# A change to a kernel

A Trainium2 kernel in raw Bass. Each change is traced through the code before it is run; then its result is given, and at the end why.

## The inputs

From the reference program:

~~~python
D_MODEL = 1024
BATCH = 1
SEQ = 256
DEPTH = 2
N_MIXERS = 2
D_FF = 2816
HG_HEADS = 8
HG_KEY = D_MODEL // HG_HEADS
HG_VAL = D_MODEL // HG_HEADS
HG_CHUNK = 64
FOX_HEADS = 16
FOX_HEAD_DIM = D_MODEL // FOX_HEADS
Q_BLOCK = 128
N_HG_LAYERS = (DEPTH + 1) // 2
N_FOX_LAYERS = DEPTH // 2
EPS = 1e-6
MASK_VALUE = -1e30
MIN_GATE = 1e-30
DEPTH_2 = 1
CHUNK = 64
SB_HEADS = 8
SB_HEAD_DIM = 64
SB_WIDTH = SB_HEADS * SB_HEAD_DIM
DA_HEADS = 4
DA_HEAD_DIM = 64
DA_V_DIM = 2 * DA_HEAD_DIM
DA_QK_WIDTH = DA_HEADS * 2 * DA_HEAD_DIM
DA_V_WIDTH = DA_HEADS * DA_V_DIM
N_SUB = 3
NEG = -1e30
IN_SIZES = (SB_WIDTH, SB_WIDTH, SB_WIDTH, DA_QK_WIDTH, DA_QK_WIDTH, DA_V_WIDTH, D_MODEL, D_MODEL)
IN_WIDTH = sum(IN_SIZES)
IN_SPLITS = tuple(int(v) for v in np.cumsum(IN_SIZES)[:-1])
_drawn_inputs = setup_inputs
def setup_inputs(seed=0):
    out = dict(first_inputs(seed))
    for name, value in second_inputs(seed + 1).items():
        if name != "x":
            out[name + "_2"] = value
    return out
def setup_inputs(seed=0):
    import zlib
    import numpy as np
    out = dict(_drawn_inputs(seed))
    spreads = {}
    factors = {'fox_q_norm_g': 7.245,
     'fox_k_norm_g': 8.0,
     'b_ada_2': 4.715,
     'da_lambda_q1_2': 40.574,
     'da_lambda_k1_2': 64.0,
     'da_lambda_q2_2': 2.96,
     'da_subln_2': 12.908}
    for name, (base, spread) in spreads.items():
        noise = np.random.default_rng([zlib.crc32(name.encode()), seed]).standard_normal(out[name].shape)
        drawn = base * np.exp(spread * noise) if base else spread * noise
        out[name] = __import__('jax').numpy.asarray(drawn.astype(out[name].dtype))
    for name, factor in factors.items():
        out[name] = (out[name] * factor).astype(out[name].dtype)
    return out
~~~

## The kernel

This version passes the check below. Parts that the changes do not touch are left out, as marked.

~~~python
import math
from contextlib import ExitStack
import numpy as np
import concourse.bass as bass
import concourse.mybir as mybir
from concourse.alu_op_type import AluOpType as ALU
F32 = mybir.dt.float32
F32R = mybir.dt.float32r
U8 = mybir.dt.uint8
ACT = mybir.ActivationFunctionType
AX_X = mybir.AxisListType.X
P = 128
T = 256
TILES = T // P
D = 1024
KD = D // P
F = 2816
FC = 256
NF = F // FC
COLS = 512
# ... lines 21 to 24 left out
HG_H = 8
# ... lines 26 to 39 left out
TM_IN = 5120
UP_BANK, HT_BANK, SMALL_BANK = 4, 6, 7
# ... lines 42 to 71 left out
    def __init__(self, kind, chunks, filled, seen, name, turned=None, norm=None):
        self.kind, self.chunks, self.filled = kind, chunks, tuple(filled)
        self.ffn, self.kept = seen["ffn"], seen["kept"]
        self.result = seen["result"]
        self.name, self.turned, self.norm = name, turned, norm
def plan():
    filled, stages = [0] * SLOTS, []
# ... lines 79 to 90 left out
        if kind in ("ffn", "out"):
# ... lines 92 to 108 left out
        self.engine, self.sem, self.n = engine, sem, 0
# ... lines 110 to 119 left out
def build(nc, a, out):
# ... lines 121 to 123 left out
    with ctx:
# ... lines 125 to 152 left out
        ps = ctx.enter_context(nc.psum_tensor("ps", [P, 8, COLS], F32))
# ... lines 154 to 182 left out
        xn = region(0, TILES, D)
# ... lines 184 to 199 left out
        def hg_kept(c, t):
            to, at = (hg_z, hg_qrow, hg_v)[c // 2], COLS * (c % 2)
            return to[:, t, at:at + COLS]
# ... lines 203 to 214 left out
        fx_qk = [region(2048 * half, TILES, D) for half in range(2)]
# ... lines 216 to 221 left out
        tm_p = region(0, TILES, TM_IN)
# ... lines 223 to 248 left out
        actT_hi_ready, actT_ready = sem("actT_hi_ready"), sem("actT_ready")
# ... lines 250 to 254 left out
        proj0_done = sem("proj0_done")
        kept0, kept1 = sem("kept0"), sem("kept1")
# ... lines 257 to 298 left out
        def acc(half, t):
            return ps[:, HALF * t + half, :]
# ... lines 301 to 303 left out
        def result_done(engine, st, t):
            if t == 0:
                engine.wait_ge(result0_done, st.result + 1)
            else:
                engine.wait_ge(split_used[3], st.filled[3] + (2 if st.kind == "ffn" else 1))
# ... lines 309 to 312 left out
        following = {id(st): nxt for st, nxt in zip(stages, stages[1:] + [None])}
# ... lines 314 to 317 left out
        def _(sp):
# ... lines 319 to 349 left out
            for st in stages:
                if st.kind == "ffn":
# ... lines 352 to 361 left out
                    down_weights(st, NF - 1, 3, 1)
                elif st.kind == "branch":
# ... lines 364 to 370 left out
                else:
# ... lines 372 to 375 left out
                    elif st.chunks > 2:
# ... lines 377 to 383 left out
        def _(pool):
# ... lines 385 to 387 left out
            pool.wait_ge(hT_turned, NF + 1)
# ... lines 389 to 428 left out
        def _(pe):
# ... lines 430 to 433 left out
            def turn_tile(st, src, t):
                pe.wait_ge(src_ready, 2 * st.turned + t + 1)
                for k in range(KD):
                    last = nc.tensor.transpose(ps[:, 2 * t + k // 4, (k % 4) * P:(k % 4 + 1) * P],
                                               src[:, t, k * P:(k + 1) * P], ident)
                    if k % 4 == 3:
                        last.then_inc(turned, 1)
            def turn_next(st, t):
                nxt = following[id(st)]
                if nxt is not None and nxt.norm is not None:
                    turn_tile(nxt, xn, t)
            def tile_product(st, to, b, t, between=None):
                tok = slice(t * P, (t + 1) * P)
                for k in range(KD):
                    s, w = 2 * b + k // 4, slice((k % 4) * COLS, (k % 4 + 1) * COLS)
                    if k == KD - 2 and between is not None:
                        between()
                    if k % 4 == 0:
                        pe.wait_ge(actT_ready, 4 * st.turned + 2 * t + k // 4 + 1)
                        pe.wait_ge(lo_ready[s], st.filled[s] + 1)
                    last = three(to, actT_hi[:, k, tok], actT_lo[:, k, tok], w_hi[:, s, w], w_lo[:, s, w],
                                 k == 0, k == KD - 1)
                    if k % 4 == 3 and t == TILES - 1:
                        last.then_inc(split_used[s], 1)
                return last
            def rounded_first(st, to, t, between=None):
                tok = slice(t * P, (t + 1) * P)
                for s in range(2):
                    pe.wait_ge(actT_hi_ready, 4 * st.turned + 2 * t + s + 1)
                    pe.wait_ge(lo_ready[s], st.filled[s] + 1)
                    for kk in range(4):
                        k, w = 4 * s + kk, slice(kk * COLS, (kk + 1) * COLS)
# ... lines 466 to 471 stand in the diff
                    for kk in range(4):
                        k, w = 4 * s + kk, slice(kk * COLS, (kk + 1) * COLS)
                        last = nc.tensor.matmul(to, actT_lo[:, k, tok], w_hi[:, s, w], start=False, stop=k == KD - 1,
                                                skip_group_check=True)
                    if t == TILES - 1:
# ... lines 477 to 488 stand in the diff
                if st.norm >= 6:
                    if st.norm == 7:
# ... lines 491 to 497 left out
            def ffn(st):
                filled, n = st.filled, st.ffn * NF
                def up(c, s):
                    slot, fills = (1, filled[1] + c) if s else first_slot(st, c)
                    pe.wait_ge(lo_ready[slot], fills + 1)
                    for t in range(TILES):
                        if s == 0:
                            pe.wait_ge(hidden_ready, 2 * (n + c) - 1 + t)
                        for kk in range(4):
# ... lines 507 to 509 left out
                            last = three(ps[:, UP_BANK + t, :], actT_hi[:, k, tok], actT_lo[:, k, tok],
# ... lines 511 to 527 left out
                def down(c, start):
                    pe.wait_ge(hT_ready, st.ffn * (NF - 1) + c + 1)
# ... lines 530 to 534 left out
                def down_half(s, f, t, start=False, stop=False, hi=hT_hi, lo=hT_lo, at=0):
                    tok = slice((t - at) * P, (t - at + 1) * P)
                    for half in range(HALF):
                        w = slice(f * D + half * COLS, f * D + (half + 1) * COLS)
                        last = three(acc(half, t), hi[:, f, tok], lo[:, f, tok], w_hi[:, s, w], w_lo[:, s, w], start, stop)
# ... lines 540 to 542 left out
                first_chunk(st, [ps[:, UP_BANK + t, :] for t in range(TILES)], up0_done)
# ... lines 544 to 551 left out
                with pe.Fori(2, NF - 1) as c:
                    up(c, 0)
                    turn_hidden(c - 1)
                    up(c, 1)
                    down(c - 1, False)
# ... lines 557 to 562 stand in the diff
                pe.wait_ge(lo_ready[3], filled[3] + 2)
                for t in range(TILES):
                    for f in range(2):
                        last = down_half(2, f, t)
                    if t == 0:
                        turn_hidden_tile(NF - 1, 1)
                    else:
# ... lines 570 to 579 stand in the diff
                filled = st.filled
                if not (isinstance(i, int) and i == 0):
                    pe.wait_ge(kept0, st.kept + 2 * i + b - 1)
                    pe.wait_ge(kept1, st.kept + 2 * i + b - 1)
                for s in (2 * b, 2 * b + 1):
                    pe.wait_ge(lo_ready[s], filled[s] + i + 1)
                    for t in range(TILES):
                        tok = slice(t * P, (t + 1) * P)
                        for kk in range(4):
                            k = 4 * (s % 2) + kk
                            w = slice(kk * COLS, (kk + 1) * COLS)
                            last = three(acc(b, t), actT_hi[:, k, tok], actT_lo[:, k, tok],
                                         w_hi[:, s, w], w_lo[:, s, w], k == 0, k == KD - 1)
                        if s % 2 and t == 0:
                            last.then_inc(proj0_done, 1)
                    last.then_inc(split_used[s], 1)
            def out_proj(st, src):
                tile_product(st, acc(0, 0), 0, 0, lambda: turn_tile(st, src, 1))
                tile_product(st, acc(1, 0), 1, 0).then_inc(result0_done, 1)
                tile_product(st, acc(0, 1), 0, 1)
                turn_next(st, 0)
                tile_product(st, acc(1, 1), 1, 1)
# ... lines 602 to 617 left out
            def hgrn(st):
                def turn(src, kind):
                    for t in range(TILES):
                        for h in range(HG_H):
                            last = nc.tensor.transpose(ps[:, 4 + 2 * t + h // 4, (h % 4) * P:(h % 4 + 1) * P],
                                                       src[:, t, h * P:(h + 1) * P], ident)
                            if h % 4 == 3:
                                last.then_inc(hg_turned, 1)
                def unit(c, t, between=None):
                    i, b = c // 2, c % 2
                    tok = slice(t * P, (t + 1) * P)
                    pe.wait_ge((kept0, kept1)[t], st.kept + c - 1)
                    for s in (2 * b, 2 * b + 1):
                        pe.wait_ge(lo_ready[s], st.filled[s] + i + 1)
                        if s % 2 and between is not None:
                            between()
                        for kk in range(4):
                            k, w = 4 * (s % 2) + kk, slice(kk * COLS, (kk + 1) * COLS)
                            last = three(acc(b, t), actT_hi[:, k, tok], actT_lo[:, k, tok],
# ... lines 637 to 639 left out
                    if t == 0:
                        last.then_inc(proj0_done if c < st.chunks - 2 else gates0_done, 1)
                def tile(r, t, h):
                    return r[:, t, h * P:(h + 1) * P]
                def score(n):
# ... lines 645 to 647 left out
                    for t in range(TILES):
# ... lines 649 to 651 left out
                        elif n:
# ... lines 653 to 663 left out
                def score_cross():
                    pe.wait_ge(hg_upd, 4 * 6 + 2)
                    pe.wait_ge(kept0, st.kept + st.chunks - 2)
                    pe.wait_ge(kept1, st.kept + st.chunks - 2)
# ... lines 668 to 671 left out
                def weigh(t):
# ... lines 673 to 675 left out
                    for h in range(HG_H):
                        to = ps[:, 4 + 2 * t + h // 4, (h % 4) * P:(h % 4 + 1) * P]
                        v = [hg_v[:, k, h * P:(h + 1) * P] for k in range(TILES)]
                        last = nc.tensor.matmul(to, hg_sc[:, t, h, :], v[t], start=True, stop=t == 0)
                        if t:
                            last = nc.tensor.matmul(to, hg_cross[:, h, :], v[0], start=False, stop=True)
                    last.then_inc(hg_out, 1)
                first_chunk(st, [acc(0, t) for t in range(TILES)], proj0_done)
                chunk(st, 0, 1)
                chunk(st, 1, 0)
                pe.wait_ge(kept0, st.kept + 2)
                pe.wait_ge(kept1, st.kept + 2)
                turn(hg_z, 0)
                chunk(st, 1, 1)
                pe.wait_ge(kept0, st.kept + 4)
                pe.wait_ge(kept1, st.kept + 4)
# ... lines 692 to 712 left out
                unit(7, 1, lambda: turn_tile(by_name["hg_out"], hg_o, 0))
            def fox(st):
                def wait_bank(c, t):
                    if c < st.chunks - 2:
                        pe.wait_ge((kept0, kept1)[t], st.kept + (3 + 2 * (c - 4)) if t == 0 else st.kept + c)
                    else:
                        pe.wait_ge((kept0, kept1)[t], st.kept + st.chunks - 2)
                        if c == st.chunks - 1:
                            pe.wait_ge(fx_gate, t + 1)
                def unit(c, t, between=None):
# ... lines 723 to 725 left out
                    for s in (2 * b, 2 * b + 1):
                        pe.wait_ge(lo_ready[s], st.filled[s] + i + 1)
                        if s % 2 and between is not None:
                            between()
# ... lines 730 to 735 left out
                    if t == 0:
                        last.then_inc(proj0_done if c < st.chunks - 2 else gates0_done, 1)
# ... lines 738 to 749 left out
                def turn(half, banks):
                    for t in range(TILES):
                        pe.wait_ge(fx_normed, 2 * half + t + 1)
                    for n, bank in enumerate(banks):
                        if bank == 5:
                            pe.wait_ge(fx_negc_ready, 3)
                        for kk in range(2):
                            for t in range(TILES):
                                at = COLS * (1 - n // 2) + (2 * (n % 2) + kk) * P
                                last = nc.tensor.transpose(ps[:, bank, kk * T + t * P:kk * T + (t + 1) * P],
                                                           fx_qk[half][:, t, at:at + P], ident)
                        last.then_inc(fx_turned, 1)
                def score(g):
                    first = (4, 1)[g % 2]
                    if g == 1:
                        pe.wait_ge(kept0, st.kept + 4)
                        pe.wait_ge(kept1, st.kept + 4)
                    elif g:
# ... lines 768 to 795 left out
                def weigh(g):
                    pe.wait_ge(fx_pT_act, g + 1)
                    pe.wait_ge(fx_pT_dve, g + 1)
                    pe.wait_ge(kept0, st.kept + 5 + g // 2)
                    pe.wait_ge(kept1, st.kept + 5 + g // 2)
                    pT = fx_s[g % 2]
                    for hh in range(4):
# ... lines 803 to 805 left out
                        to = [ps[:, (4, 1)[g % 2], t * T + hh * FOX_D:t * T + (hh + 1) * FOX_D] for t in range(TILES)]
                        nc.tensor.matmul(to[0], b[0], v[0], start=True, stop=True, skip_group_check=True)
                        nc.tensor.matmul(to[1], b[1], v[0], start=True, stop=False, skip_group_check=True)
                        last = nc.tensor.matmul(to[1], b[2], v[1], start=False, stop=True, skip_group_check=True)
                    last.then_inc(fx_pv, 1)
                first_chunk(st, [acc(0, t) for t in range(TILES)], proj0_done)
                chunk(st, 0, 1)
                after_second_chunk(st)
                forget_gates()
                chunk(st, 1, 0)
                spread_gates()
                turn(0, (6, 7, 4, 5))
                chunk(st, 1, 1)
# ... lines 819 to 825 left out
                pe.wait_ge(kept1, st.kept + 5)
# ... lines 827 to 841 left out
                unit(7, 1, lambda: turn_tile(by_name["fox_out"], fx_v, 0))
            def token_mixer(st):
                mix = following[id(st)]
                def unit(c, t):
                    i, b = c // 2, c % 2
                    tok = slice(t * P, (t + 1) * P)
                    if c > 2:
                        pe.wait_ge((kept0, kept1)[t], st.kept + c)
# ... lines 850 to 857 left out
                    if t == 0:
                        last.then_inc(proj0_done, 1)
                def turn(at, first):
                    for k in range(4):
                        for t in range(TILES):
                            last = nc.tensor.transpose(ps[:, first + k // 2, (k % 2) * T + t * P:(k % 2) * T + (t + 1) * P],
                                                       tm_p[:, t, at + k * P:at + (k + 1) * P], ident)
                    last.then_inc(tm_turned, 1)
                def wait_kept(c):
                    pe.wait_ge(kept0, st.kept + c)
                    pe.wait_ge(kept1, st.kept + c)
                def sb_scores(j):
# ... lines 870 to 872 left out
                    elif j >= 2:
# ... lines 874 to 892 left out
                def sb_weigh(j):
# ... lines 894 to 897 left out
                    for hh in range(2):
                        h = 2 * j + hh
                        v = [tm_p[:, k, 1024 + h * SB_D:1024 + (h + 1) * SB_D] for k in range(TILES)]
# ... lines 901 to 905 left out
                def da_scores(h):
# ... lines 907 to 909 left out
                    elif h >= 2:
# ... lines 911 to 925 left out
                def da_weigh(h):
# ... lines 927 to 931 left out
                    v = [tm_p[:, k, 2560 + h * DA_V:2560 + (h + 1) * DA_V] for k in range(TILES)]
# ... lines 933 to 943 left out
                def branch_unit(n, half, t, between=None):
# ... lines 945 to 948 left out
                    else:
                        pe.wait_ge((kept0, kept1)[at], st.kept + st.chunks)
# ... lines 951 to 953 left out
                    for kk in range(4):
# ... lines 955 to 957 left out
                        if kk == 2 and between is not None:
                            between()
                        last = three(ps[:, 6 + at % 2, :], actT_hi[:, k, tok], actT_lo[:, k, tok],
                                     w_hi[:, s, w], w_lo[:, s, w], kk == 0, kk == 3)
                    if t:
                        last.then_inc(split_used[s], 1)
                    else:
                        last.then_inc(branch_half, 1)
                first_chunk(st, [acc(0, t) for t in range(TILES)], proj0_done)
                after_first_chunk(st)
                pe.wait_ge(lam_one, 1)
                nc.tensor.matmul(ps[:, 5, 0:1], C["ones"][0:1, :], lam_one_col, start=True, stop=True).then_inc(lam_wide, 1)
                chunk(st, 0, 1)
                after_second_chunk(st)
                unit(2, 0)
                wait_kept(2)
                pe.wait_ge(lam_ready, 1)
                turn(0, 4)
# ... lines 976 to 1025 left out
                branch_unit(1, 1, 1, lambda: turn_tile(by_name["tm_out"], tm_p[:, :, 3072:4096], 0))
# ... lines 1027 to 1033 left out
            for st in stages:
                if st.norm == 0:
                    turn_tile(st, xn, 0)
                if st.kind == "ffn":
                    ffn(st)
                elif st.name == "hg_in":
                    hgrn(st)
                elif st.name == "fox_in":
                    fox(st)
                elif st.name == "tm_in":
                    token_mixer(st)
                elif st.kind == "out":
                    out_proj(st, {"hg_out": hg_o, "fox_out": fx_v, "tm_out": tm_p[:, :, 3072:4096]}[st.name])
        @block.scalar
        def _(act):
            step = InOrder(act, act_step)
            def split_hi(s, n):
                act.wait_ge(raw_loaded[s], 32 * (n + 1))
                if positive(n):
                    act.wait_ge(split_used[s], n)
                nc.scalar.copy(w_hi[:, s, :], raw[:, s, :]).then_inc(hi_ready[s], 1)
            def turn(st, b):
                act.wait_ge(turned, 4 * st.turned + b + 1)
                src, ks, tok = turned_bank(b)
                if st.name == "hg_out":
                    last = nc.scalar.activation(actT_hi[:, ks, tok], src, ACT.Copy, scale=hg_g_col)
                elif st.norm is None:
                    last = nc.scalar.copy(actT_hi[:, ks, tok], src)
                else:
                    for kk in range(4):
                        k = ks.start + kk
                        if st.norm < 6:
                            last = nc.scalar.activation(actT_hi[:, k, tok], src[:, kk, :], ACT.Copy,
                                                        scale=norm_cols[:, st.norm * KD + k:st.norm * KD + k + 1])
                        else:
                            i = st.norm - 6
                            if b == kk == 0:
                                act.wait_ge(mod_ready, i + 1)
                            last = nc.scalar.activation(actT_hi[:, k, tok], src[:, kk, :], ACT.Identity,
                                                        bias=modc[:, i, 0, k:k + 1], scale=mod_scale[:, i, k:k + 1])
                last.then_inc(actT_hi_ready, 1)
            def norm(st, t):
                n = st.norm
                if n:
                    act.wait_ge(x_ready, 2 * (n - 1) + t + 1)
                else:
                    act.wait_ge(x_loaded[t], 16)
                nc.scalar.activation(junk[:, t, :], x[:, t, :], ACT.Square, accum_out=n_ss[:, t:t + 1]).then_inc(squares, 1)
                act.wait_ge(squares, 2 * n + t + 1)
                nc.scalar.activation(n_std[:, t:t + 1], n_ss[:, t:t + 1], ACT.Sqrt, bias=eps_col, scale=1.0 / D).then_inc(stds, 1)
            def post(st, t):
                i = st.result - 6
# ... lines 1086 to 1095 left out
            def second_chunk(st):
                if st.kind == "ffn":
                    split_hi(3, st.filled[3])
            def after_ffn(st, nxt):
                post(st, 0)
                if nxt is None:
                    post(st, 1)
                    return
# ... lines 1104 to 1114 stand in the diff
                        post(st, t)
                    norm(nxt, t)
                    for b in range(2):
                        if t == 0:
                            split_hi(b, nxt.filled[b])
                        elif b == 0:
                            second_chunk(nxt)
                        turn(nxt, 2 * t + b)
            def wide(st):
                if st.norm >= 6:
                    act.wait_ge(gate_wide, st.norm - 6 + 1)
                    act.wait_ge(ada_summed, ADA_N * 3)
                    nc.scalar.copy(gate_row.rearrange("p (h n) -> p h n", h=HALF), ps[:, HT_BANK:HT_BANK + 2, :])\
                        .then_inc(gate_row_ready, 1)
            def ffn(st):
                filled, n = st.filled, st.ffn * NF
# ... lines 1131 to 1139 stand in the diff
                wide(st)
                split_hi(1, filled[1] + 1)
                if st.norm == 0:
                    vectors()
                with act.Fori(1, NF - 1) as c:
                    split_hi(2, filled[2] + c - 1)
                    turned_hi(c - 1)
                    split_hi(0, filled[0] + c)
                    silu(c)
                    split_hi(1, filled[1] + c + 1)
# ... lines 1150 to 1156 stand in the diff
                        act.wait_ge(result0_done, st.result + 1)
# ... lines 1158 to 1166 stand in the diff
            def hgrn(st):
                def weights(c):
                    for s in (2 * (c % 2), 2 * (c % 2) + 1):
                        split_hi(s, st.filled[s] + c // 2)
                def keep(c):
                    act.wait_ge(proj0_done, st.kept + c + 1)
                    nc.scalar.copy(hg_kept(c, 0), acc(c % 2, 0)).then_inc(kept0, 1)
                def gate(c, t):
                    b = c % 2
                    if t == 0:
                        act.wait_ge(gates0_done, b + 1)
                    else:
                        act.wait_ge(split_used[2 * b + 1], st.filled[2 * b + 1] + st.chunks // 2)
                    nc.scalar.activation(hg_g[:, t, b * COLS:(b + 1) * COLS], acc(b, t), ACT.Silu).then_inc(hg_gate, 1)
                nxt = following[id(st)]
# ... lines 1182 to 1205 left out
                split_hi(0, nxt.filled[0])
                split_hi(1, nxt.filled[1])
# ... lines 1208 to 1220 left out
                split_hi(2, nxt.filled[2])
                split_hi(3, nxt.filled[3])
                turn(nxt, 2)
                turn(nxt, 3)
            def fox(st):
                def weights(c):
                    for s in (2 * (c % 2), 2 * (c % 2) + 1):
                        split_hi(s, st.filled[s] + c // 2)
                def keep(c):
                    act.wait_ge(proj0_done, st.kept + c + 1)
                    if c < 4:
                        to, got = fx_qk[c // 2][:, 0, COLS * (c % 2):COLS * (c % 2 + 1)], acc(c % 2, 0)
                    else:
                        to, got = fx_v[:, 0, COLS * (c % 2):COLS * (c % 2 + 1)], ps[:, 0, :]
                    nc.scalar.copy(to, got).then_inc(kept0, 1)
                def gate(c, t):
                    b = c % 2
# ... lines 1238 to 1242 left out
                def squared(half):
                    for t in range(TILES):
                        if t:
                            act.wait_ge(kept1, st.kept + 2 * half + 2)
                        else:
                            act.wait_ge(kept0, st.kept + 2 * half + 2)
                            if half:
                                act.wait_ge(fx_mean, 2)
                        nc.scalar.activation(fx_sq[:, t, :], fx_qk[half][:, t, :], ACT.Square).then_inc(fx_squared, 1)
# ... lines 1252 to 1255 left out
                def queries(half, banks):
                    for n, bank in enumerate(banks):
# ... lines 1258 to 1270 left out
                def turned_p(g):
                    act.wait_ge(fx_pT, g + 1)
                    nc.scalar.copy(fx_s[g % 2][:, 0:COLS], ps[:, (4, 1)[g % 2], :]).then_inc(fx_pT_act, 1)
                nxt = following[id(st)]
# ... lines 1275 to 1306 left out
                split_hi(0, nxt.filled[0])
                split_hi(1, nxt.filled[1])
# ... lines 1309 to 1313 left out
                split_hi(2, nxt.filled[2])
                split_hi(3, nxt.filled[3])
                turn(nxt, 2)
                turn(nxt, 3)
            def token_mixer(st):
                mix = following[id(st)]
                nxt = following[id(mix)]
                def weights(c):
                    for s in (2 * (c % 2), 2 * (c % 2) + 1):
                        split_hi(s, st.filled[s] + c // 2)
                def keep(c):
                    act.wait_ge(proj0_done, st.kept + c + 1)
                    nc.scalar.copy(tm_p[:, 0, c * COLS:(c + 1) * COLS], acc(c, 0) if c < 2 else ps[:, 6, :]).then_inc(kept0, 1)
                def queries(n, first, to):
                    act.wait_ge(tm_turned, n)
                    nc.scalar.mul(to.rearrange("p (b k) t -> p b (k t)", b=2), ps[:, first:first + 2, :], SB_D ** -0.5)\
                        .then_inc(tm_q_ready, 1)
                def softplus(j):
# ... lines 1332 to 1344 left out
                def keep_ya():
                    for b in range(2):
                        act.wait_ge(sb_y, 2 * b + 2)
                        nc.scalar.copy(ya_raw[:, 2 * b:2 * b + 2, :], ps[:, 4 + b, :].rearrange("p (k t) -> p k t", k=2))\
                            .then_inc(ya_kept, 1)
                def round_ya(t):
# ... lines 1351 to 1353 left out
                    else:
                        act.wait_ge(proj0_done, st.kept + st.chunks)
                    tok = slice(t * P, (t + 1) * P)
                    nc.scalar.copy(actT_hi[:, 0:4, tok], ya_raw[:, :, tok]).then_inc(ya_hi, 1)
# ... lines 1358 to 1365 left out
                def turned_probs(h):
# ... lines 1367 to 1369 left out
                    nc.scalar.copy(da_probsT[h % 2].rearrange("p a b -> p (a b)"), ps[:, 2 * (h % 2), 0:P + T])\
                        .then_inc(da_pT_ready, 1)
                def gates(n):
                    for t in range(TILES):
                        act.wait_ge((kept0, kept1)[t], st.kept + 8 + 2 * n)
                        g = tm_p[:, t, 3072 + n * D:3072 + (n + 1) * D]
# ... lines 1376 to 1413 left out
                split_hi(0, mix.filled[0])
                split_hi(1, mix.filled[1])
# ... lines 1416 to 1424 left out
                split_hi(2, mix.filled[2])
                act.wait_ge(yd_mean, 1)
                nc.scalar.activation(d_std, d_ss, ACT.Sqrt, bias=eps_col, scale=1.0 / DA_V).then_inc(yd_std, 1)
                split_hi(3, mix.filled[3])
                gates(1)
                split_hi(0, nxt.filled[0])
# ... lines 1431 to 1441 left out
            def vectors():
# ... lines 1443 to 1449 left out
                nc.scalar.copy(zf_hi[:, :, :], zf_raw[:, :, :]).then_inc(zf_rounded, 1)
# ... lines 1451 to 1474 left out
            for st in stages:
                nxt = following[id(st)]
                if st.kind == "ffn":
                    ffn(st)
                    after_ffn(st, nxt)
                elif st.name == "hg_in":
                    hgrn(st)
                elif st.name == "fox_in":
                    fox(st)
                elif st.name == "tm_in":
                    token_mixer(st)
                elif st.kind == "out":
# ... lines 1487 to 1489 left out
        def _(dve):
            step = InOrder(dve, dve_step)
            def split_lo(s, n):
                dve.wait_ge(hi_ready[s], n + 1)
                nc.vector.tensor_tensor(w_lo[:, s, :], raw[:, s, :], w_hi[:, s, :].bitcast(F32), ALU.subtract)\
                    .then_inc(lo_ready[s], 1)
            def turn(st, b):
# ... lines 1497 to 1501 left out
                elif st.norm is None:
                    last = nc.vector.tensor_tensor(lo, src, hi, ALU.subtract)
                elif st.norm < 6:
# ... lines 1505 to 1521 left out
            def norm(st, t):
                dve.wait_ge(stds, 2 * st.norm + t + 1)
                step(nc.vector.reciprocal(n_rstd[:, t:t + 1], n_std[:, t:t + 1]))
                nc.vector.tensor_scalar(xn[:, t, :], x[:, t, :], n_rstd[:, t:t + 1], None, ALU.mult).then_inc(src_ready, 1)
# ... lines 1526 to 1542 left out
            def residual(st, t):
                if st.result < 6:
                    result_done(dve, st, t)
                    for half in range(HALF):
                        at = x[:, t, half * COLS:(half + 1) * COLS]
                        last = nc.vector.scalar_tensor_tensor(at, acc(half, t), 1.0 if st.kind == "out" else 0.5, at,
                                                              ALU.mult, ALU.add)
                        if half == 0:
                            step.mark(last)
                    step.wait()
                    last.then_inc(x_ready, 1)
                else:
                    dve.wait_ge(post_std, 2 * (st.result - 6) + t + 1)
                    step(nc.vector.reciprocal(n_rstd[:, 2 + t:3 + t], n_std[:, 2 + t:3 + t]))
                    for half in range(HALF):
                        at = slice(half * COLS, (half + 1) * COLS)
                        step.mark(nc.vector.scalar_tensor_tensor(xn[:, t, at], acc(half, t), n_rstd[:, 2 + t:3 + t],
                                                                 gate_row[:, at], ALU.mult, ALU.mult))
                    step.wait()
                    nc.vector.tensor_tensor(x[:, t, :], x[:, t, :], xn[:, t, :], ALU.add).then_inc(x_ready, 1)
            def second_chunk(st):
                if st.kind == "ffn":
                    split_lo(3, st.filled[3])
            def after_ffn(st, nxt):
                if st.result < 6:
                    residual(st, 0)
                    last_lo(st, 1)
                else:
                    last_lo(st, 1)
                    residual(st, 0)
                if nxt is None:
# ... lines 1574 to 1599 stand in the diff
                def turned_lo(c):
                    dve.wait_ge(hT_hi_ready, st.ffn * (NF - 1) + c + 1)
                    nc.vector.tensor_tensor(hT_lo[:, :, :], ps[:, HT_BANK, :].rearrange("p (f t) -> p f t", f=2),
                                            hT_hi[:, :, :].bitcast(F32), ALU.subtract).then_inc(hT_ready, 1)
                def product(c):
                    for t in range(TILES):
                        dve.wait_ge(gate_ready, 2 * (n + c) + t + 1)
                        nc.vector.tensor_tensor(hidden[:, t, :], gate[:, t, :], ps[:, UP_BANK + t, FC:COLS], ALU.mult)\
                            .then_inc(hidden_ready, 1)
                product(0)
                split_lo(1, filled[1] + 1)
                if st.norm == 0:
                    vectors()
                with dve.Fori(1, NF - 1) as c:
                    split_lo(2, filled[2] + c - 1)
                    turned_lo(c - 1)
                    split_lo(0, filled[0] + c)
                    product(c)
                    split_lo(1, filled[1] + c + 1)
                split_lo(2, filled[2] + NF - 2)
                turned_lo(NF - 2)
                split_lo(3, filled[3] + 1)
                product(NF - 1)
                last_lo(st, 0)
# ... lines 1624 to 1629 stand in the diff
                                        hT_last_hi[:, :, :].bitcast(F32), ALU.subtract).then_inc(hT_last_ready, 1)
            def hgrn(st):
                def weights(c):
                    for s in (2 * (c % 2), 2 * (c % 2) + 1):
                        split_lo(s, st.filled[s] + c // 2)
                def keep(c):
                    s = 2 * (c % 2) + 1
                    dve.wait_ge(split_used[s], st.filled[s] + c // 2 + 1)
                    nc.vector.tensor_copy(hg_kept(c, 1), acc(c % 2, 1)).then_inc(kept1, 1)
                def spread(v, h):
                    return v.unsqueeze(2).to_broadcast([P, D // (2 * h), h])
                def update(n):
                    h, last_level = LEVELS[n], n == len(LEVELS) - 1
                    for t in range(TILES):
                        dve.wait_ge(hg_scored, 2 * n + t + 1)
# ... lines 1645 to 1655 left out
                def masked(n):
# ... lines 1657 to 1660 left out
                    for t in range(TILES):
                        if n == 0:
                            dve.wait_ge(hg_scored, t + 1)
                            to, got = hg_sc[:, t, :, :], ps[:, 4 + 2 * t:6 + 2 * t, :].rearrange("p b (h n) -> p (b h) n", h=4)
                            m_all = m.unsqueeze(1).to_broadcast([P, HG_H, P])
                        else:
                            dve.wait_ge(hg_masked, 2 * (n - 1) + t + 1)
                            to = hg_sc[:, t, :, :].rearrange("p g (n two h) -> p g n two h", two=2, h=h)[:, :, :, 1, :]
                            got = ps[:, 4 + 2 * (n % 2) + t, :].rearrange("p (g n h) -> p g n h", g=HG_H, h=h)
                            m_all = m.rearrange("p (n h) -> p n h", h=h).unsqueeze(1).to_broadcast([P, HG_H, P // (2 * h), h])
                        nc.vector.copy_predicated(to, m_all, got).then_inc(hg_masked, 1)
                nxt = following[id(st)]
# ... lines 1673 to 1716 left out
                split_lo(0, nxt.filled[0])
# ... lines 1718 to 1721 left out
                split_lo(1, nxt.filled[1])
# ... lines 1723 to 1744 left out
                split_lo(2, nxt.filled[2])
                split_lo(3, nxt.filled[3])
                turn(nxt, 2)
                turn(nxt, 3)
            def fox(st):
                def weights(c):
                    for s in (2 * (c % 2), 2 * (c % 2) + 1):
                        split_lo(s, st.filled[s] + c // 2)
                def keep(c):
                    s = 2 * (c % 2) + 1
                    dve.wait_ge(split_used[s], st.filled[s] + c // 2 + 1)
                    if c < 4:
                        to, got = fx_qk[c // 2][:, 1, COLS * (c % 2):COLS * (c % 2 + 1)], acc(c % 2, 1)
                    else:
                        to, got = fx_v[:, 1, COLS * (c % 2):COLS * (c % 2 + 1)], ps[:, 7, :]
                    nc.vector.tensor_copy(to, got).then_inc(kept1, 1)
                def mean(half):
                    for t in range(TILES):
# ... lines 1763 to 1766 left out
                def normed(half):
# ... lines 1768 to 1770 left out
                    for t in range(TILES):
                        qk = fx_qk[half][:, t, :].rearrange("p (g n) -> p g n", n=FOX_D)
# ... lines 1773 to 1792 left out
                def keys(half, banks):
                    for n, bank in enumerate(banks):
# ... lines 1795 to 1839 left out
                nxt = following[id(st)]
# ... lines 1841 to 1873 left out
                split_lo(0, nxt.filled[0])
# ... lines 1875 to 1879 left out
                split_lo(1, nxt.filled[1])
# ... lines 1881 to 1888 left out
                split_lo(2, nxt.filled[2])
                split_lo(3, nxt.filled[3])
                turn(nxt, 2)
                turn(nxt, 3)
            def token_mixer(st):
                mix = following[id(st)]
                nxt = following[id(mix)]
                def weights(c):
                    for s in (2 * (c % 2), 2 * (c % 2) + 1):
                        split_lo(s, st.filled[s] + c // 2)
                def keep(c):
                    s = 2 * (c % 2) + 1
                    dve.wait_ge(split_used[s], st.filled[s] + c // 2 + 1)
                    nc.vector.tensor_copy(tm_p[:, 1, c * COLS:(c + 1) * COLS], acc(c, 1) if c < 2 else ps[:, 7, :])\
                        .then_inc(kept1, 1)
                def keys(n, first, to):
                    dve.wait_ge(tm_turned, n)
                    nc.vector.tensor_copy(to.rearrange("p (b k) t -> p b (k t)", b=2), ps[:, first:first + 2, :])\
                        .then_inc(tm_k_ready, 1)
# ... lines 1908 to 1952 left out
                def gated(n, half, t):
# ... lines 1954 to 1959 left out
                    g = tm_p[:, t, 3072 + n * D + at:3072 + n * D + at + COLS]
                    nc.vector.tensor_tensor(g, g, ps[:, 6 + half, :], ALU.mult).then_inc(branch_gated, 1)
                    if n:
                        dve.wait_ge(branch_gated, 4 + 2 * t + half + 1)
                        ga = tm_p[:, t, 3072 + at:3072 + at + COLS]
# ... lines 1965 to 2093 left out
def kernel(**inputs):
# ... lines 2095 to 2103 left out
    got = run_bass_kernel_spmd(nc, [{f"{name}_dram": v for name, v in arrays.items()}], core_ids=[0])
    return got.results[0]["out_dram"]
~~~

## The check

Each version is built for the chip and then run in the instruction-level simulator with its race detector on. The run must end, and the outputs must be finite and agree with the reference within bounds. A version can fail by a data race, a semaphore race, a deadlock, NaN or inf, wrong values, a read of memory that it has not written, or a refusal by the build. The simulator fills memory that was never written with NaN and refuses most reads of bytes that still belong to an earlier tile. The race detector takes semaphore waits and drains, with what follows from them, as order. Queue order serves between TensorE's matmuls and transposes, except in the row-tile case below; on another engine it does not order a compute instruction's write after an earlier compute instruction's read, whatever the distance. It also counts as data races, when nothing orders them, two engines on one PSUM bank and 32-partition quadrant, reads included; two matmuls from different row tiles of one tiling mode into one bank and quadrant; and two Pool instructions in which different Q7 cores both read or both write the same 16 partitions, the cores being counted from each operand's start partition. A wait on an engine's compute instruction covers its earlier compute instructions. Most reads of SBUF or PSUM bytes last written under another tensor's name are refused, padding included.

## Change 1, to the kernel above

~~~diff
--- before.py
+++ after.py
@@ -466,6 +466,7 @@
                         for half in (w_hi, w_lo):
                             nc.tensor.matmul(to, actT_hi[:, k, tok], half[:, s, w], start=k == 0 and half is w_hi, stop=False,
                                              skip_group_check=True)
+                for s in range(2):
                     if s and between is not None:
                         between()
                     pe.wait_ge(actT_ready, 4 * st.turned + 2 * t + s + 1)
@@ -477,12 +478,8 @@
                         last.then_inc(split_used[s], 1)
                 return last
             def first_chunk(st, banks, tile0_done):
-                if st.kind == "ffn":
-                    rounded_first(st, banks[0], 0, lambda: turn_tile(st, xn, 1)).then_inc(tile0_done, 1)
-                    rounded_first(st, banks[1], 1)
-                    return
-                tile_product(st, banks[0], 0, 0, lambda: turn_tile(st, xn, 1)).then_inc(tile0_done, 1)
-                tile_product(st, banks[1], 0, 1)
+                rounded_first(st, banks[0], 0, lambda: turn_tile(st, xn, 1)).then_inc(tile0_done, 1)
+                rounded_first(st, banks[1], 1)
             def after_first_chunk(st):
                 if st.norm == 0:
                     turn_vectors()
@@ -557,6 +554,8 @@
                 up(NF - 1, 0)
                 turn_hidden(NF - 2)
                 up(NF - 1, 1)
+                nxt = following[id(st)]
+                early = nxt is not None and st.result < 6
                 pe.wait_ge(hT_ready, (st.ffn + 1) * (NF - 1))
                 turn_hidden_tile(NF - 1, 0)
                 pe.wait_ge(lo_ready[2], filled[2] + NF - 1)
@@ -570,10 +569,12 @@
                         last.then_inc(split_used[2], 1)
                     pe.wait_ge(hT_last_ready, 2 * st.ffn + t + 1)
                     for f in range(2):
+                        if f and t and early:
+                            turn_next(st, 0)
                         last = down_half(3, f, t, stop=f == 1, hi=hT_last_hi, lo=hT_last_lo, at=t)
                     last.then_inc(split_used[3] if t else result0_done, 1)
-                turn_next(st, 0)
-                nxt = following[id(st)]
+                if not early:
+                    turn_next(st, 0)
                 if nxt is not None and nxt.kind == "in" and nxt.norm > 1:
                     ada_reduce(0 if nxt.name == "fox_in" else 2)
             def chunk(st, i, b):
@@ -1104,11 +1105,11 @@
                 norm(nxt, 0)
                 post(st, 1)
                 turn(nxt, 0)
+                turn(nxt, 1)
                 norm(nxt, 1)
-                for b in range(1, 4):
-                    if b == 2:
-                        second_chunk(nxt)
-                    turn(nxt, b)
+                second_chunk(nxt)
+                turn(nxt, 2)
+                turn(nxt, 3)
             def after_out(st, nxt):
                 for t in range(TILES):
                     if st is not None:
@@ -1131,9 +1132,11 @@
                 def turned_hi(c):
                     act.wait_ge(hT_turned, st.ffn * (NF + 1) + c + 1)
                     nc.scalar.copy(hT_hi[:, :, :], ps[:, HT_BANK, :].rearrange("p (f t) -> p f t", f=2)).then_inc(hT_hi_ready, 1)
-                def silu(c):
+                def silu(c, between=None):
                     act.wait_ge(up0_done, n + c + 1)
                     nc.scalar.activation(gate[:, 0, :], ps[:, UP_BANK, 0:FC], ACT.Silu).then_inc(gate_ready, 1)
+                    if between is not None:
+                        between()
                     act.wait_ge(split_used[1], filled[1] + c + 1)
                     nc.scalar.activation(gate[:, 1, :], ps[:, UP_BANK + 1, 0:FC], ACT.Silu).then_inc(gate_ready, 1)
                 silu(0)
@@ -1150,7 +1153,8 @@
                 split_hi(2, filled[2] + NF - 2)
                 turned_hi(NF - 2)
                 split_hi(3, filled[3] + 1)
-                silu(NF - 1)
+                nxt = following[id(st)]
+                silu(NF - 1, (lambda: split_hi(0, nxt.filled[0])) if nxt is not None else None)
                 def last_hi(t):
                     act.wait_ge(hT_turned, st.ffn * (NF + 1) + NF + t)
                     if t:
@@ -1158,9 +1162,7 @@
                     nc.scalar.copy(hT_last_hi[:, :, :], ps[:, HT_BANK + t, 0:2 * P].rearrange("p (f t) -> p f t", f=2))\
                         .then_inc(hT_last_rounded, 1)
                 last_hi(0)
-                nxt = following[id(st)]
                 if nxt is not None:
-                    split_hi(0, nxt.filled[0])
                     split_hi(1, nxt.filled[1])
                 load_sqrt()
                 last_hi(1)
@@ -1574,26 +1576,28 @@
                     residual(st, 1)
                     return
                 norm(nxt, 0)
-                split_lo(1, nxt.filled[1])
                 residual(st, 1)
                 turn(nxt, 0)
+                turn(nxt, 1)
                 norm(nxt, 1)
-                for b in range(1, 4):
-                    if b == 2:
-                        second_chunk(nxt)
-                    turn(nxt, b)
+                second_chunk(nxt)
+                turn(nxt, 2)
+                turn(nxt, 3)
                 diagonal_gate(nxt)
             def after_out(st, nxt):
-                for t in range(TILES):
-                    if st is not None:
-                        residual(st, t)
-                    norm(nxt, t)
-                    for b in range(2):
-                        if t == 0:
-                            split_lo(b, nxt.filled[b])
-                        elif b == 0:
-                            second_chunk(nxt)
-                        turn(nxt, 2 * t + b)
+                if st is not None:
+                    residual(st, 0)
+                norm(nxt, 0)
+                split_lo(0, nxt.filled[0])
+                turn(nxt, 0)
+                split_lo(1, nxt.filled[1])
+                if st is not None:
+                    residual(st, 1)
+                turn(nxt, 1)
+                norm(nxt, 1)
+                second_chunk(nxt)
+                turn(nxt, 2)
+                turn(nxt, 3)
                 diagonal_gate(nxt)
             def ffn(st):
                 filled, n = st.filled, st.ffn * NF
@@ -1624,6 +1628,7 @@
                 nxt = following[id(st)]
                 if nxt is not None:
                     split_lo(0, nxt.filled[0])
+                    split_lo(1, nxt.filled[1])
             def last_lo(st, t):
                 dve.wait_ge(hT_last_rounded, 2 * st.ffn + t + 1)
                 nc.vector.tensor_tensor(hT_last_lo[:, :, :], ps[:, HT_BANK + t, 0:2 * P].rearrange("p (f t) -> p f t", f=2),
~~~

### Trace

1. The hunks, in order.
- `rounded_first`: one `s` loop becomes two. The rounded products of both slots come first, then `between`, the `actT_ready` wait and the `actT_lo` products.
- `first_chunk`: every stage kind now uses `rounded_first`. Targets are `banks[0]` and `banks[1]`.
- PE `ffn` tail: with `early` (`st.result < 6`), `turn_next(st, 0)` runs before the last `down_half` of tile 1. It writes PSUM banks 0 and 1.
- ACT `after_ffn`: `turn(nxt, 1)` moves before `norm(nxt, 1)`.
- ACT `silu`: gains `between`, which carries `split_hi(0, nxt.filled[0])`.
- ACT `ffn`: the later `split_hi(0, ...)` is removed.
- DVE `after_ffn`: `split_lo(1)` leaves, and `turn(nxt, 1)` moves before `norm(nxt, 1)`.
- DVE `after_out`: unrolled, with `residual(st, 1)` ahead of `turn(nxt, 1)`.
- DVE `ffn`: `split_lo(1, nxt.filled[1])` is added after `split_lo(0, ...)`.

2. `rounded_first`, for an ffn stage. Trip s=0 waits `actT_hi_ready >= 4*turned+1` and `lo_ready[0]`, then issues eight matmuls from `actT_hi`. Trip s=1 waits for +2 and `lo_ready[1]` and does the same. In the second loop, s=0 waits `actT_ready` +1, and s=1 first calls `between`, which is `turn_tile(st, xn, 1)`. The `start` flag is true only for k=0 with `w_hi`, and `stop` only at k=7 in the lo loop, so one group is formed over one bank. The targets are `ps[:, UP_BANK + t, :]`, banks 4 and 5. The transposes use `2 * t + k // 4`, banks 0 to 3, so they are disjoint. Can the wait for the second hi half hang? It needs ACT `turn(nxt, 1)`, which waits `turned >= 4*turned+2`, and `turn_tile` of tile 0 has already supplied that. It closes for ffn.

3. `first_chunk`, for the in stages. `hgrn`, `fox` and `token_mixer` call `first_chunk(st, [acc(0, t) for t in range(TILES)], proj0_done)`, and `acc` is `ps[:, HALF * t + half, :]`. The loops over `range(HALF)` cover 1024 columns in pieces of 512, so HALF is 2. Hence `banks[0]` is bank 0 and `banks[1]` is bank 2. The transposes of the same stage's tile 0 go to banks 0 and 1, and those of tile 1 to banks 2 and 3. So the product's target is also the bank that holds transposed activations.

4. Who reads bank 0 after the transpose? ACT `turn` waits `turned >= 4*st.turned + b + 1`, takes `src, ks, tok = turned_bank(b)`, writes `actT_hi` and increments `actT_hi_ready`. DVE `turn` then forms the remainder; its printed branch is `nc.vector.tensor_tensor(lo, src, hi, ALU.subtract)`. It needs both `hi` and `src`, so it reads the transposed bank after ACT's rounding. The branch for `norm < 6` is left out in its details, but a remainder of scaled data also needs the unrounded source, and no printed line copies that bank elsewhere.

5. What did the old path wait for? `tile_product` at k=0 has `pe.wait_ge(actT_ready, 4 * st.turned + 2 * t + k // 4 + 1)`. That count covers the lo part of bank 0, so DVE's read was complete before the `start=True` matmul overwrote the bank. In the new path the waits before the first matmul are only `actT_hi_ready >= 4*turned+1` and `lo_ready[0] >= filled[0]+1`. The `actT_ready` wait now follows sixteen matmuls into bank 0.

6. Could `lo_ready` supply the order by covering earlier DVE work? Take an in stage that follows an ffn. DVE runs `split_lo(0, nxt.filled[0])` and `split_lo(1, nxt.filled[1])` at the end of `ffn`, and only later, in `after_ffn`, `turn(nxt, 0)` and `turn(nxt, 1)`. Those two increments come before the turns, so they cover neither. In the unrolled `after_out`, `split_lo(0)` also precedes `turn(nxt, 0)`, and the first matmul waits only for `lo_ready[0]`. The `src_ready` and `turned` counts behind bank 0 also come before `turn(nxt, 0)`.

7. So DVE `turn(nxt, 0)` reads bank 0 once `actT_hi_ready` reaches 4*turned+1, and PE writes bank 0 on the very same count. Neither waits for the other. The matmul writes all 128 partitions, so every quadrant overlaps. The Trainium skill, on its PSUM page, says TensorE writing and VectorE reading one bank and quadrant together raises `PSUM_COLLISION`, and the engines have no mutual order without a semaphore. Beyond the collision, the write can destroy the source before the remainder is taken.

8. Tile 1 repeats it. `rounded_first(st, banks[1], 1)` waits `actT_hi_ready >= 4*turned+3` and writes bank 2, while DVE `turn(nxt, 2)` reads bank 2 for the remainder. The preceding tile-0 waits reach only `actT_ready` 4*turned+2. Again nothing orders them.

9. PE early `turn_next(st, 0)`: does it hang? It needs `src_ready` from DVE `norm(nxt, 0)`. DVE does `residual(st, 0)` on `result0_done`, which tile 0's last product has already incremented; then `last_lo(st, 1)`, whose ACT partner `last_hi(1)` needs the hidden transpose issued earlier; then `norm(nxt, 0)`, fed by ACT `norm` after `x_ready`. None needs the pending f=1 product. Banks 0 and 1 were read by `residual(st, 0)` before `src_ready`. `residual(st, 1)` comes after that norm on DVE, so its wait on `split_used[3]` blocks nothing upstream. It closes.

10. `silu` with `split_hi(0, nxt.filled[0])`: this waits `split_used[0]`, whose last use is `up(NF-1, 0)`. That precedes `up(NF-1, 1)`, which raises `up0_done`. Closed by PE's order. `split_lo(1)` on DVE needs `hi_ready[1]`, which ACT gives after `last_hi(0)`; that needs only the hidden tile 0 transpose, after `product(NF - 1)`. No cycle.

11. `after_out`: `residual(st, 1)` for an out stage waits `split_used[3]` at filled+1, given by `tile_product(st, acc(1, 1), 1, 1)`, or `post_std` when `result >= 6`. ACT's `post(st, 1)` comes after its own `turn(nxt, 1)`, which needs only `turned`. The DVE turn is not a prerequisite, so no cycle shows.

12. Weighing: no deadlock is seen, so the run reaches the first in stage. There the missing `actT_ready` wait leaves PE's write of bank 0 unordered with DVE's read, on every schedule. Wrong remainders are a possible second effect, met later. The forecast is a data race on PSUM bank 0.

Verdict before the run: it fails with a data race (chance of passing: 4 in 100).

### Result

The version failed with a data race.

~~~text
PsumBankConflict: PSUM bank conflict (core 0): DVE READ(ps) and the earlier PE WRITE(ps) both use PSUM bank 0, partitions 0-31, and nothing orders them: the earlier instruction is PE instruction #879 and engine DVE is only synchronized with PE instructions through #863.
Prior Instruction I-1403 :  PE Matmult out=[dt.float32@ps_set:[[4096, 128], [1, 512]]] in=[dt.float32r@w_lo_set+3584:[[8192, 128], [1, 512]], dt.float32r@actT_hi_set+1792:[[2048, 128], [1, 128]]] start_tensor_calc=False stop_tensor_calc=False tile_size=(128, 128) tile_position=(0, 0) 
Current Instruction I-7407 : DVE TensorScalarPtr wait:S[actT_hi_ready]>=5 out=[dt.float32r@actT_lo_set:[[2048, 128], [1, 128]]] in=[dt.float32@ps_set:[[4096, 128], [1, 128]], dt.float32@cols_set+8:[[192, 128], [1, 1]], dt.float32@actT_hi_set:[[2048, 128], [1, 128]]] op0=AluOpType.mult reverse0=False op1=AluOpType.subtract reverse1=False apply_transpose=False is_tensor_scalar_addr=False is_scalar_tensor_tensor=True is_tensor_tensor_scan=False negate_second_output=False 
~~~

## Trying a fix

Steps 7 and 8 found it: PE #879 is `rounded_first`'s last rounded product into bank 0; I-7407 is DVE's tile-0 remainder read, waiting only for `actT_hi_ready>=5`. For non-ffn stages, `actT_ready` of `4 * st.turned + 2 * t + 1` must precede each tile's first product, curing bank 2 too.

~~~diff
--- before.py
+++ after.py
@@ -461,4 +461,6 @@
                 for s in range(2):
                     pe.wait_ge(actT_hi_ready, 4 * st.turned + 2 * t + s + 1)
+                    if s == 0 and st.kind != "ffn":
+                        pe.wait_ge(actT_ready, 4 * st.turned + 2 * t + 1)
                     pe.wait_ge(lo_ready[s], st.filled[s] + 1)
                     for kk in range(4):
~~~

The counts cover DVE `turn(st, 0)` before bank 0 is overwritten and `turn(st, 2)` before bank 2; banks 1 and 3 are no product targets, so their rounded products may still precede the remainders. DVE needs only transposes already issued, so no cycle appears. The early turn, the reordered splits and left-out lines of the `in` stages remain a risk, since the run stopped before most of them, but their printed waits close. Chance of passing: 86 in 100.

The patched version passed the check.

The run confirms the added `actT_ready` wait in the simulator; the patched version was not run on a chip. It cures the fault by ordering each tile's first product after DVE's read of its target bank. The lines of DVE `turn` that raise `actT_ready` are left out, so that the added count covers the read of the target bank rests on those lines as well as on the pass. The try is too broad where it calls banks 1 and 3 no product targets: they are none in `first_chunk`, but `acc(1, t)` makes them the targets of the second chunk, which comes after the `actT_ready` waits of `rounded_first`. DVE's turns also need more than transposes: after an ffn stage they follow `residual(st, 1)`, whose last product PE has already issued. In non-ffn stages it gives up the overlap of slot 0's rounded products with that first remainder; slot 1's may still precede the second remainder. No other hunk was tested alone, and the printed code shows no further place to mend.

## Why change 1 failed

The deciding rule is in the message and on the Trainium skill's PSUM page: PE writing and DVE reading one bank and quadrant need order. Before the change, `tile_product` waited for `actT_ready` before its first product, and ffn stages had banks 4 and 5 as targets. A chip can be harmed, by `PSUM_COLLISION` or by a source overwritten before its remainder is taken.

The trace in hindsight. Steps 3 to 5, 7 and 8 found the real cause. Step 6 is false where it says "the first matmul waits only for `lo_ready[0]`": it also waits for `actT_hi_ready`, as step 5 had listed, and neither covers DVE's read. Step 4 inferred the `norm < 6` remainder from a left-out branch; the message confirms that it reads `ps`. Step 8's race on bank 2 follows from the same waits, but the message does not name it; the patched version orders that bank too. Step 9 did not mention the wait under `if t:` in `last_hi`, `act.wait_ge(result0_done, st.result + 1)`; tile 0's last product has already raised that count, so its closure stands. The patched version keeps the early transpose and the reordered ACT and DVE work, and its pass supports steps 9 to 11 on deadlock in the simulator.

To carry over. When matmuls move ahead of the wait for the low half of a split operand, check whether their PSUM target is the bank from which another engine still computes that low half. Do this for each stage kind that newly shares the helper.
